# A change to a kernel

A Trainium2 kernel in raw Bass. Each change is traced through the code before it is run; then its result is given, and at the end why.

## The inputs

From the reference program:

~~~python
D_MODEL = 1024
BATCH = 1
SEQ = 256
DEPTH = 2
CHUNK = 64
Q_BLOCK = 128
MLA_HEADS = 8
MLA_NOPE = 64
MLA_ROPE = 32
MLA_V = 64
Q_LORA = 384
KV_LORA = 256
ROPE_THETA = 10000.0
SB_HEADS = 8
SB_DIM = 64
C_HEADS = 16
C_DIM = 64
LEFT_CHUNKS = 8
BAND = (LEFT_CHUNKS + 1) * CHUNK
REL_CLIP = 256
D_FF = -(-8 * D_MODEL // (3 * 256)) * 256
EVEN_IN = Q_LORA + KV_LORA + MLA_ROPE + 3 * SB_HEADS * SB_DIM
MIX_EVEN = MLA_HEADS * MLA_V + SB_HEADS * SB_DIM
MIX_ODD = C_HEADS * C_DIM
N_EVEN = (DEPTH + 1) // 2
N_ODD = DEPTH // 2
RMS_EPS = 1e-6
DEPTH_2 = 1
HEAD_DIM = 64
W_BR = D_MODEL // 2
N_BRANCH = 3
H_A = W_BR // HEAD_DIM
MOBA_BLOCK = 256
MOBA_TOPK = 3
MOBA_QCHUNK = 32
DIL_PAIRS = ((128, 1), (512, 4), (2048, 16))
N_DIL = len(DIL_PAIRS)
H_B = W_BR // HEAD_DIM
DIL_QCHUNK = 64
H_C = W_BR // HEAD_DIM
KV_C = 2
SWA_WINDOW = 128
N_BUCKETS = 32
REL_MAX_DIST = 2048
H_TOT = H_A + N_DIL * H_B + H_C
OFF_A = 0
OFF_B = H_A
OFF_C = H_A + N_DIL * H_B
EPS = 1e-6
def setup_inputs(seed=0):
    out = dict(first_inputs(seed))
    for name, value in second_inputs(seed + 1).items():
        if name != "x":
            out[name + "_2"] = value
    return out
def setup_inputs(seed=0):
    import zlib
    import numpy as np
    out = dict(_drawn_inputs(seed))
    spreads = {}
    factors = {'ev_g_cq': 8.0,
     'ev_g_ckv': 6.355,
     'od_rel_bias': 4.66,
     'ln_g_2': 8.0,
     'qk_g_2': 8.0,
     'sinks_2': 189.834,
     'rel_bias_2': 2.863}
    for name, (base, spread) in spreads.items():
        noise = np.random.default_rng([zlib.crc32(name.encode()), seed]).standard_normal(out[name].shape)
        drawn = base * np.exp(spread * noise) if base else spread * noise
        out[name] = __import__('jax').numpy.asarray(drawn.astype(out[name].dtype))
    for name, factor in factors.items():
        out[name] = (out[name] * factor).astype(out[name].dtype)
    return out
~~~

## The kernel

This version passes the check below. Parts that the changes do not touch are left out, as marked.

~~~python
import math
from contextlib import ExitStack
import numpy as np
import concourse.bass as bass
from concourse import mybir
P = 128
TB = 2
S = TB * P
D = 1024
KT = D // P
FF = 2816
FT = 256
# ... lines 13 to 15 left out
HD = 64
MLA_QK = 96
BR = 512
REL = 383
MASKED = -1e30
EPS = 1e-6
HEAD0 = (0, 8, 32)
STICK_TOP = 30.0 * HD ** 0.5
MIX0, CQ, CKV, FFN0, MIX1, FFN1, FINAL, LN2 = range(8)
# ... lines 25 to 31 stand in the diff
    def __init__(self):
        self.unit = 0
        self.slot = 0
        self.chunk = 0
        self.pair = 0
        self.turn = 0
        self.bank = 0
# ... lines 39 to 43 left out
def build_program(nc, x, w_in0, w_uq, w_ukv, w_out0, w_qkv, rel_band, w_out1, w_gate, w_up, w_down, g_final,
                  w_in2, sinks, w_branch, w_out2, gains_col, rel_tab, identity, strict_mask, chunk_mask, rope, dist_mask, out):
    f32, f32r = mybir.dt.float32, mybir.dt.float32r
    ALU, ACT, AX = mybir.AluOpType, mybir.ActivationFunctionType, mybir.AxisListType
    rel_rows = nc.dram_tensor("rel_rows", [40, REL], f32, kind="Internal").ap()
    class_rows = nc.dram_tensor("class_rows", [16, P - 1], f32, kind="Internal").ap()
    class_out_rows = [nc.dram_tensor(f"class_out_rows{i}", [S, BR], f32, kind="Internal").ap() for i in range(2)]
    stat_rows = [nc.dram_tensor(f"stat_rows{i}", [S, 16], f32, kind="Internal").ap() for i in range(2)]
    ctx = ExitStack()
    with ctx:
        def sb(name, shape, dt=f32):
            return ctx.enter_context(nc.sbuf_tensor(name, shape, dt))
        def sem(name):
            return ctx.enter_context(nc.semaphore(name))
        h = sb("h", [P, TB, D])
        uT_hi = sb("uT_hi", [P, KT, S], f32r)
        uT_lo = sb("uT_lo", [P, KT, S], f32r)
        oT_hi = sb("oT_hi", [P, KT, S], f32r)
        oT_lo = sb("oT_lo", [P, KT, S], f32r)
# ... lines 63 to 65 left out
        bias = sb("bias", [P, 4, 8, S])
# ... lines 67 to 82 left out
        negmax8 = sb("negmax8", [P, TB, 8])
        total8 = sb("total8", [P, TB, 8])
        negmax = sb("negmax", [P, TB, 40])
        total = sb("total", [P, TB, 40])
# ... lines 87 to 91 left out
        flat_bias = bias[:, :, :, :].rearrange("p a b c -> p (a b c)")
        flat_heads = heads[:, :, :, :].rearrange("p a b c -> p (a b c)")
        class_stats, stats = [bias[:, 3, 0, 128 + 64 * i:192 + 64 * i].rearrange("p (g b k h) -> p g b k h", g=2, b=TB, k=2)
# ... lines 95 to 103 left out
        keeps = [flat_bias[:, 768 * i:768 * i + 768].rearrange("p (j c) -> p j c", j=2) for i in range(2)]
        sticks = [flat_bias[:, 768 * i:768 * i + 768].rearrange("p (j c) -> p j c", j=2) for i in (2, 3)]
        kT_mla = flat_bias[:, 4352:6400].rearrange("p (t c) -> p t c", t=4)
        k_rot = flat_bias[:, 6400:6464].rearrange("p (b c) -> p b c", b=TB)
        cq = flat_bias[:, 6528:7296].rearrange("p (b c) -> p b c", b=TB)
        ckv = flat_bias[:, 7296:7808].rearrange("p (b c) -> p b c", b=TB)
        q_mla = flat_heads[:, 0:1536].rearrange("p (b n c) -> p b n c", b=TB, c=MLA_QK)
        k_mla = flat_heads[:, 1536:3072].rearrange("p (b n c) -> p b n c", b=TB, c=MLA_QK)
        v_mla = flat_heads[:, 3072:4096].rearrange("p (b c) -> p b c", b=TB)
        window_kvs = flat_bias[:, 5632:6144].rearrange("p (b c) -> p b c", b=TB)
# ... lines 114 to 120 stand in the diff
        rel_f = flat_heads[0:40, 0:REL]
        dist_m = flat_heads[0:40, 384:384 + REL]
        thin = flat_heads[0:40, 1024:1024 + HD]
        acc = [ctx.enter_context(nc.psum_tensor(f"acc{i}", [P, 512], f32)) for i in range(4)]
        pair_ps = ctx.enter_context(nc.psum_tensor("pair_ps", [P, 2, 512], f32))
# ... lines 126 to 128 left out
        pair_banks = [pair_ps[:, 0, :], pair_ps[:, 1, :]]
# ... lines 130 to 149 left out
        selector = bias[:, 2, 4:8, P:P + HD]
        v_tiles = [[qkv[:, 2, blk, :].rearrange("p (t c) -> p t c", t=4) for blk in range(TB)],
                   [bias[:, 2, 0:4, P:S], bias[:, 3, 3:7, P:S]]]
        def logit_tile(kind, t):
            return turn_ps if kind != "mla" and t % 2 else pair_ps
        def prob_tile(kind, t):
            return pair_ps if (kind == "last" and t % 2) or (kind, t) == ("band", 5) else turn_ps
# ... lines 157 to 166 left out
        def turned_probs(kind, t):
            return more_probs[kind][t % 2] if kind in more_probs and t % 4 > 1 else prT[:, t % 2, :, :]
# ... lines 169 to 187 left out
        turned = sem("turned")
        turned_hi = sem("turned_hi")
# ... lines 190 to 208 left out
        prT_act = sem("prT_act")
        prT_dve = sem("prT_dve")
# ... lines 211 to 223 left out
        band_full = sem("band_full")
        band_ready = sem("band_ready")
        bias_full = [sem(f"bias_full{i}") for i in range(5)]
# ... lines 227 to 244 left out
        def since(e, s, v):
            if isinstance(v, int) and v <= 0:
                return
# ... lines 248 to 253 stand in the diff
        @block.sync
        def _(sp):
            n = Ordinals()
            for blk in range(TB):
                sp.dma_start(h[:, blk, :], x[0].rearrange("(b p) c -> p b c", p=P)[:, blk, :]).then_inc(x_loaded[blk], 16)
            def load(parts):
                since(sp, lo_done, n.unit - (RING - 1))
                for dst, src in parts:
                    sp.dma_start(dst, src).then_inc(raw_full[n.slot], 32 // len(parts))
                n.next_unit()
            def rows(w, kt0, nkt, cols):
                return w[kt0 * P:(kt0 + nkt) * P, cols].rearrange("(k p) c -> p k c", p=P)
            def view(nkt, width):
                return w_raw[:, n.slot, 0:nkt * width].rearrange("p (k c) -> p k c", k=nkt)
            def chunk_units(w, nkt, cols, width):
                for kt0 in range(0, nkt, 4):
                    m = min(4, nkt - kt0)
                    load([(view(m, width), rows(w, kt0, m, cols))])
            def proj_units(w, order=(0, 2, 4, 6)):
                for kt0 in order:
                    load([(view(2, D), rows(w, kt0, 2, slice(0, D)))])
            def step_units(layer, c):
                for kt0 in (0, 4):
                    v = view(4, 2 * FT)
                    load([(v[:, :, 0:FT], rows(w_gate[layer], kt0, 4, bass.ds(c * FT, FT))),
                          (v[:, :, FT:2 * FT], rows(w_up[layer], kt0, 4, bass.ds(c * FT, FT)))])
            def down_unit(layer, c):
                src = w_down[layer][bass.ds(c * FT, FT), :].rearrange("(k p) c -> p k c", p=P)
                load([(view(2, D), src)])
# ... lines 283 to 298 left out
            def unit_in_parts(kt0, parts):
                v = view(4, 512)
                for k0, m, full in parts:
                    for i in range(2):
                        sp.dma_start(v[:, k0:k0 + m, 256 * i:256 * i + 256],
                                     rows(w_in0, kt0 + k0, m, bass.ds(672 + 512 * i, 256))).then_inc(full, 16)
# ... lines 305 to 326 left out
            with sp.Fori(0, 3) as g:
                n.unit = u0 + g * 6
                for i in range(3):
                    chunk_units(w_in2, KT, bass.ds(g * BR + (2048 + 1536 * i), BR), 512)
# ... lines 331 to 334 left out
            for c0 in (6656, 7936):
                chunk_units(w_in2, KT, slice(c0, c0 + 512), 512)
            for i in range(3):
                for half in range(2):
                    c0 = 8448 + D * i + 512 * half
                    chunk_units(w_in2, KT, slice(c0, c0 + 512), 512)
                    chunk_units(w_branch[i], 4, slice(512 * half, 512 * half + 512), 512)
            proj_units(w_out2)
            for i, (blk, half) in enumerate(quarters):
                c = slice(512 * half, 512 * half + 512)
                for j, part in enumerate([c] if i < 3 else last_parts):
                    sp.wait_ge(h_ready, 19 + i + j)
                    sp.dma_start(out[0].rearrange("(b p) c -> p b c", p=P)[:, blk, part], h[:, blk, part]).then_inc(stored, 16)
            sp.wait_ge(stored, 16 * 5)
        @block.gpsimd
        def _(pool):
            pool.memset(eps[:, :], EPS).then_inc(eps_set, 1)
            pool.memset(ones, 1.0).then_inc(eps_set, 1)
            pool.wait_ge(x_loaded[1], 16)
# ... lines 354 to 360 stand in the diff
            pool.wait_ge(tables, 32)
            for c0, c1, b0, b1 in bucket_runs():
                values = tab[:, b0:b1]
                if b1 - b0 == 1:
                    values = values.broadcast_to([40, c1 - c0])
                done = nc.gpsimd.tensor_tensor(rel_f[:, c0:c1], values, dist_m[:, c0:c1], ALU.add)
            done.then_inc(rel_ready, 1)
            pool.wait_ge(rel_ready, 1)
            nc.gpsimd.tensor_copy(thin, rel_f[:, P - 1:REL:4]).then_inc(thinned, 1)
            pool.dma_start(rel_rows[0:40, :], rel_f).then_inc(rel_stored, 16)
# ... lines 371 to 391 stand in the diff
                    pool.dma_start(bias[HD * b:HD * b + HD, g, :, 0:HD],
                                   bass.AP(class_rows.tensor, 8 * (g - 2) * (P - 1), [[1, HD], [P - 1, 8], [1, HD]]))\
                        .then_inc(bias_full[g], 16)
            nc.gpsimd.tensor_copy(selector.rearrange("p c (b i) -> p c b i", b=TB),
# ... lines 396 to 403 stand in the diff
                for b in range(2):
                    pool.dma_start(class_out_rows[i].rearrange("(i b m) c -> b i m c", b=2, m=2)[b],
                                   heads[HD * b:HD * b + HD, :, 32:40, :].rearrange("p m n d -> p m (n d)"))\
                        .then_inc(rows_stored, 16)
# ... lines 408 to 421 left out
        def _(pe):
            n = Ordinals()
            n.h, n.fresh, n.late = 0, None, None
            mm, transpose = nc.tensor.matmul, nc.tensor.transpose
# ... lines 426 to 429 left out
            def half_unit(o, x_hi, x_lo, kts, parts, blk, first, last, inside=None):
# ... lines 431 to 497 left out
            def chunk(x_hi, x_lo, nkt, width, x_kt=0, banks=acc[0:2], reads=0):
                for k0 in range(0, nkt, 4):
                    m = min(4, nkt - k0)
                    chunk_unit(x_hi, x_lo, range(x_kt + k0, x_kt + k0 + m), width, k0 == 0, k0 + m == nkt,
                               banks=banks, reads=reads)
            def proj_half(kts, blk, first, last, ahead=0):
# ... lines 504 to 507 left out
                for k, kt in enumerate(kts):
                    xh, xl = oT_hi[:, kt, tokens(blk)], oT_lo[:, kt, tokens(blk)]
                    for i, (xp, wp) in enumerate(((xh, wh), (xh, wl), (xl, wh))):
                        for half in range(2):
                            done = mm(acc[2 * blk + half][:, :], xp, wp[:, k, 512 * half:512 * half + 512],
                                      start=first and k == 0 and i == 0, stop=last and k == 1 and i == 2)
# ... lines 514 to 518 left out
            def proj_unit(kts, first, last):
                for blk in range(TB):
                    proj_half(kts, blk, first, last)
            def turn(tile, nkt, banks):
                for k in range(nkt):
                    for blk in range(TB):
                        c0 = (k % 2) * S + blk * P
                        done = transpose(banks[k // 2][:, c0:c0 + P], tile(k, blk), ident[:, :])
                    if k % 2 or k == nkt - 1:
                        done.then_inc(turned, 1)
                        n.bank = n.bank + 1
            def turn_part(norm, blk, part):
                for kt in range(4 * part, 4 * part + 4):
                    c0 = (kt % 2) * S + blk * P
# ... lines 533 to 544 stand in the diff
                    for bank, kt0, m in input_banks:
                        for k in range(m):
                            done = transpose(bank[:, S * k + P * blk:S * k + P * blk + P],
                                             h[:, blk, P * (kt0 + k):P * (kt0 + k) + P], ident[:, :])
# ... lines 549 to 552 left out
                keep_busy(2)
            def closing_unit(kt0, ahead=0, norm=None, low=None):
# ... lines 555 to 559 left out
                def columns(bank, blk, cols, first=False):
                    for k, kt in enumerate((kt0, kt0 + 1)):
                        xh, xl = oT_hi[:, kt, tokens(blk)], oT_lo[:, kt, tokens(blk)]
                        for j, (xp, wp) in enumerate(((xh, wh), (xh, wl), (xl, wh))):
                            if low is not None and (blk, k, j) == (0, 0, 2):
                                pe.wait_ge(turned_lo, low)
                            done = mm(bank, xp, wp[:, k, cols], start=first and k == 0 and j == 0, stop=k == 1 and j == 2)
# ... lines 567 to 577 left out
                if norm is None:
                    columns(acc[3][:, 0:256], 1, last_parts[0]).then_inc(proj_done, 1)
                    columns(turn_banks[0][:, 0:256], 1, last_parts[1], first=True).then_inc(unit_used, 1)
# ... lines 581 to 593 left out
            def turn_tokens(t, bank, keys=True):
                for i in range(4 if keys else 2):
                    src = qkv[:, i // 2, i % 2, P * (t % 4):P * (t % 4) + P]
                    done = transpose(bank[:, P * i:P * i + P], src, ident[:, :])
# ... lines 598 to 604 left out
            def logits(kind, t, pair0, turn0, keys_of=None):
                if kind == "last":
                    if t < 2:
                        pe.wait_ge(qkT_read, turn0 + (2, 4)[t])
                    if t == 2:
                        pe.wait_ge(prT_act, pair0 + 2)
                        pe.wait_ge(prT_dve, pair0 + 2)
                else:
                    pe.wait_ge(qkT_read, turn0 + (t + 1))
                    if kind in copied_ahead:
                        if t % 2 == 0:
                            since(pe, logit_read, pair0 + t - 1)
                        if t in copied_ahead[kind]:
                            pe.wait_ge(prT_act, pair0 + copied_ahead[kind][t])
                            pe.wait_ge(prT_dve, pair0 + copied_ahead[kind][t])
# ... lines 620 to 622 left out
                if kind == "mla":
                    for j in range(2):
                        q, k = [tile[0:MLA_QK, t, S * j:S * j + S] for tile in (qkT, kT_mla)]
                        mm(out[:, j, 0:128], q[:, 0:128], k[:, 0:128], start=True, stop=True)
                        done = mm(out[:, j, 128:384], q[:, 128:256], k, start=True, stop=True)
# ... lines 628 to 642 stand in the diff
                    pe.wait_ge(normed, pair0 + (t + 1) - 4)
                else:
                    pe.wait_ge(prob_done, pair0 + (t + 1))
                if kind == "last":
# ... lines 647 to 649 left out
                else:
                    since(pe, prT_act, pair0 + t)
                    since(pe, prT_dve, pair0 + t)
                for j in range(2):
                    for i in range(3):
                        done = transpose(prob_tile(kind, t)[:, j, P * i:P * i + P],
                                         probs_of(kind, t)[:, j, P * i:P * i + P], ident[:, :])
                done.then_inc(prT_done, 1)
            def value_columns(t, blk, c0, v_tile):
                if v_tile is None:
                    c0 = P + HD * (t % 4 // 2)
                    return window_kvs[:, blk, c0:c0 + HD]
                return v_tile[blk][:, c0 // P, c0 % P:c0 % P + HD]
            def values(kind, t, pair0, v_tile=v_tiles[0]):
                pe.wait_ge(prT_act, pair0 + (t + 1))
                pe.wait_ge(prT_dve, pair0 + (t + 1))
# ... lines 666 to 670 left out
                for blk in range(TB):
                    for j in range(2):
                        c0 = P * (t % 4) + HD * j
                        v = v_mla[:, blk, c0:c0 + HD] if kind == "mla" else value_columns(t, blk, c0, v_tile)
                        done = mm(bank[HD * j:HD * j + HD, P * blk:S], v,
                                  turned_probs(kind, t)[:, j, S * blk:S * blk + S - P * blk],
                                  start=blk == 0, stop=blk == 1, skip_group_check=True)
# ... lines 678 to 686 left out
            def class_logits(pair0, turn0):
                pe.wait_ge(qkT_read, turn0 + 4)
                for t in range(4):
                    for m in range(2):
                        for b in range(2):
                            c0 = HD * (2 * b + m)
                            for j in range(2):
                                q, k = [qkT[HD * j:HD * j + HD, t, S * i + c0:S * i + c0 + HD] for i in range(2)]
                                o0 = P * t + HD * m
                                done = mm(pair_ps[HD * b:HD * b + HD, j, o0:o0 + HD], q, k, start=True, stop=True,
                                          skip_group_check=True)
# ... lines 698 to 705 left out
            def class_values(pair0, v_tile):
                pe.wait_ge(prT_act, pair0 + 4)
                pe.wait_ge(prT_dve, pair0 + 4)
                pe.wait_ge(out_read, pair0)
                pe.wait_ge(out_copied, pair0 - 16)
                for t in range(4):
                    for j in range(2):
                        for b in range(2):
                            for m in range(2):
                                c0, o0 = P * t + HD * b, P * t + HD * j
                                done = mm(class_outs[m][HD * b:HD * b + HD, o0:o0 + HD],
                                          class_turned[HD * m:HD * m + HD, j, c0:c0 + HD],
                                          v_tile[b][HD * m:HD * m + HD, t, HD * j:HD * j + HD], start=True, stop=True,
                                          skip_group_check=True)
# ... lines 720 to 744 left out
            def first_turns(qk, pairs=None):
                if pairs is not None:
                    pe.wait_ge(prT_act, pairs)
                    pe.wait_ge(prT_dve, pairs)
# ... lines 749 to 820 left out
            def gates_and_attend(kind, qk, copied, closing):
# ... lines 822 to 837 left out
                def end(s):
                    if s == 0:
                        pe.wait_ge(prT_act, pair0)
                        pe.wait_ge(prT_dve, pair0)
# ... lines 842 to 876 left out
            def band_mixer():
# ... lines 878 to 910 left out
                output_piece(0, 0, 0, first=True).then_inc(unit_used, 1)
                probs(7)()
                output_piece(2, 1, 0)
                pe.wait_ge(prT_act, pair0 + 6)
                pe.wait_ge(prT_dve, pair0 + 6)
# ... lines 916 to 924 left out
            def first_mixer():
# ... lines 926 to 942 left out
                def all_turned():
                    pe.wait_ge(prT_act, 4)
                    pe.wait_ge(prT_dve, 4)
# ... lines 946 to 996 left out
                out_piece(0, 0, first=True).then_inc(unit_used, 1)
# ... lines 998 to 1126 left out
        def _(act):
# ... lines 1128 to 1140 left out
            def round_unit(ahead=2, width=UNIT):
# ... lines 1142 to 1144 left out
                activation(w_hi[:, slot, 0:width], w_raw[:, slot, 0:width], ACT.Copy).then_inc(hi_done, 1)
# ... lines 1146 to 1202 left out
            def copy_block(blk, copies):
# ... lines 1204 to 1207 left out
                for i, (dst, src, func, scale) in enumerate(copies):
                    done = activation(dst, src, func, scale=scale)
# ... lines 1210 to 1216 left out
            def plain(dst, width=512, banks=acc[0:2]):
                return lambda blk: [(dst(blk), banks[blk][:, 0:width], ACT.Copy, scale_of(blk))]
            def copy_pair(t, keys=True):
                bank = qk_banks[t]
                act.wait_ge(qkT_done, n.turn + 1)
                done = activation(qkT[:, t, 0:S], bank[:, 0:S], ACT.Copy, scale=g_now[:, 0:1])
                if keys:
                    done = activation(qkT[:, t, S:2 * S], bank[:, S:2 * S], ACT.Copy, scale=g_now[:, 1:2])
                done.then_inc(qkT_read, 1)
                n.turn = n.turn + 1
            def keep_odds(t):
# ... lines 1228 to 1231 left out
                link(activation(keep, odds, ACT.Ln, bias=1.0))
                activation(keep, keep, ACT.Exp, scale=-1.0).then_inc(keep_done, 1)
            def exponentiate(kind, t, pair0, head0):
                act.wait_ge(max_done, pair0 + (t + 1) - 4)
                pr = probs_of(kind, t)
                for blk in range(TB):
                    cols = key_cols(blk)[0]
                    for j in range(2):
                        head = slice(2 * (t % 4) + j, 2 * (t % 4) + j + 1)
                        done = activation(pr[:, j, cols], pr[:, j, cols], ACT.Exp,
                                          bias=negmax8[:, blk, head], accum_out=total8[:, blk, head])
# ... lines 1243 to 1249 stand in the diff
            def round_two(kind, t, pair0, kt0):
                act.wait_ge(out_done, pair0 + (t + 2))
                activation(oT_hi[:, kt0 + t:kt0 + t + 2, :].rearrange("p k t -> p (k t)"), two_outs(kind, t), ACT.Copy)\
                    .then_inc(out_hi, 2)
            def project(chunks, early=0):
                s = 0
                later = None
                for done in chunks:
                    for _ in range(2):
                        if s >= early:
# ... lines 1260 to 1263 left out
                        if 2 <= s:
                            activation(parted(oT_hi, s - 2), in_turn(uT_hi, s - 2).bitcast(f32), ACT.Copy).then_inc(parted_hi, 1)
                        s += 1
                    later = done()
            def copy_outputs(half, pair0, outs):
                act.wait_ge(out_done, pair0 + 2 * (half + 1))
                activation(outs[half], acc[3][:, :].rearrange("p (t c) -> p t c", t=2), ACT.Copy).then_inc(out_copied, 2)
            def class_exponentials(j, pair0):
                act.wait_ge(max_done, pair0 + 2 * (j + 1) - 4)
                for t in range(4):
                    for m in range(2):
                        head = slice(2 * t + j, 2 * t + j + 1)
                        pr = class_probs[:, j, t, m, :]
                        done = activation(pr, pr, ACT.Exp, bias=negmax8[:, m, head], accum_out=total8[:, m, head])
                done.then_inc(prob_done, 2)
            def copy_class_probs(pair0):
                act.wait_ge(prT_done, pair0 + 2)
                activation(class_turned[:, 0, :], turn_ps[:, 0, :], ACT.Copy).then_inc(prT_act, 4)
            def copy_class_outputs(pair0):
                act.wait_ge(out_done, pair0 + 4)
                since(act, rows_stored, 8 * (pair0 - 24))
                activation(sorted_outs[0], class_outs[0][:, :], ACT.Copy).then_inc(out_copied, 4)
# ... lines 1286 to 1352 left out
            def gates_and_attend(chunks, kind, head0, gains, after_gates, branch_turned):
# ... lines 1354 to 1359 left out
                def first():
# ... lines 1361 to 1387 left out
            def heads_copy(half):
                def run(blk):
                    dst = qkv[:, 0:2, blk, 256 * half:256 * half + 256]
# ... lines 1391 to 1395 left out
            def turned_copy(dst, bank):
                act.wait_ge(qkT_done, n.turn + 1)
                activation(dst, bank[0:dst.shape[0], :], ACT.Copy).then_inc(qkT_read, 1)
# ... lines 1399 to 1470 left out
            def first_mixer():
# ... lines 1472 to 1481 left out
                def ukv_copy(i):
                    def run(blk):
                        src = acc[blk][:, :].rearrange("p (n c) -> p n c", c=128)
# ... lines 1485 to 1657 left out
            def part_of(unit, k0, m, full, hi):
                c = slice(512 * k0, 512 * (k0 + m))
                act.wait_ge(full, 32)
                activation(w_hi[:, unit, c], w_raw[:, unit, c], ACT.Copy).then_inc(hi, 1)
# ... lines 1662 to 1708 left out
            u0, c0, p0, t0, local0, base0 = n.unit, n.chunk, n.pair, n.turn, n.raw_local, n.raw_base
            own0, s0, q0, r0 = own[0], n.sums, n.squares, n.roots
# ... lines 1711 to 1771 left out
        def _(dve):
# ... lines 1773 to 1849 left out
            def maxima(kind, t, pair0, head0, bias_of):
# ... lines 1851 to 1854 left out
                for blk in range(TB):
                    cols, mask_cols = key_cols(blk)
                    done = v.scalar_tensor_tensor(pr[:, :, cols][:, :, ::-1],
                                                  logit_tile(kind, t)[:, :, cols][:, :, ::-1], scale,
                                                  bias_of(t, mask_cols), ALU.mult, ALU.add)
                done.then_inc(logit_read, 1)
                dve.wait_ge(logit_read, pair0 + (t + 1))
                for blk in range(TB):
                    done = v.tensor_reduce(negmax8[:, blk, 2 * (t % 4):2 * (t % 4) + 2], pr[:, :, key_cols(blk)[0]],
                                           op=ALU.max, axis=AX.X, negate=True)
                done.then_inc(max_done, 1)
            def class_maxima(pair0, table):
                dve.wait_ge(logit_done, pair0 + 4)
                dve.wait_ge(prT_done, pair0)
                for j in range(2):
                    for m in range(2):
                        done = v.scalar_tensor_tensor(class_probs[:, j, :, m, ::-1],
                                                      pair_ps[:, j, :].rearrange("p (t m k) -> p t m k", t=4, m=2)[:, :, m, ::-1],
                                                      HD ** -0.5, table[:, j:8:2, 0:HD], ALU.mult, ALU.add)
                    done.then_inc(logit_read, 2)
                for j in range(2):
                    dve.wait_ge(logit_read, pair0 + 2 * (j + 1))
                    v.tensor_reduce(negmax8[:, :, j:8:2].rearrange("p m t -> p t m"), class_probs[:, j, :, :, :],
                                    op=ALU.max, axis=AX.X, negate=True).then_inc(max_done, 2)
            def copy_class_probs(pair0):
                dve.wait_ge(prT_done, pair0 + 4)
                v.tensor_copy(class_turned[:, 1, :], turn_ps[:, 1, :]).then_inc(prT_dve, 4)
            def stick_odds(t):
                pr = logit[:, t % 3, :, :]
                dve.wait_ge(logit_done, t + 1)
                since(dve, prT_done, t - 2)
# ... lines 1886 to 1892 stand in the diff
                dve.wait_ge(keep_done, t + 1)
                for blk in range(TB):
                    cols = key_cols(blk)[0]
                    width = cols.stop - cols.start
                    for j in range(2):
                        done = v.tensor_tensor_scan(sticks[t % 2][:, j, cols][:, ::-1], keeps[t % 2][:, j, cols][:, ::-1],
                                                    ones[:, 0:width], 1.0, ALU.mult, ALU.mult)
                link(done)
            def stick_weights(t):
                pr = logit[:, t % 3, :, :]
# ... lines 1903 to 1909 stand in the diff
                for blk in range(TB):
                    for j in range(2):
                        pr = probs_of(kind, t)[:, j, key_cols(blk)[0]]
                        done = v.tensor_scalar_mul(pr, pr, rtotal[:, t % 2, blk, j:j + 1])
                done.then_inc(normed, 1)
            def outputs(kind, t, pair0, kt0):
                dve.wait_ge(out_hi, pair0 + (t + 1))
                v.tensor_tensor(oT_lo[:, kt0 + t, :], out_bank(kind, t)[:, 0:S],
# ... lines 1918 to 1930 left out
                v.tensor_copy(sorted_outs[1], class_outs[1][:, :]).then_inc(out_read, 4)
            def keep_sums(head0):
                if head0 in (16, 24):
                    i = head0 // 8 - 2
# ... lines 1935 to 1942 stand in the diff
                    return bias[:, 2 + t // 4, 2 * (t % 4):2 * (t % 4) + 2, back(cols)]
                def tops(t):
                    maxima("band", t, pair0, None, table)
                def norm(t):
                    normalise("band", t, pair0)
                def probs(t):
                    copy_probs(t, pair0, "band")
                def outs(t):
# ... lines 1951 to 1957 stand in the diff
                slot_step()
                norm(1)
                probs(0)
                slot_step()
# ... lines 1962 to 2004 left out
            def project_and_attend(kind, head0, bias_of, sums, norms_of):
# ... lines 2006 to 2018 left out
                if head0 == 0:
                    dve.wait_ge(scale_sorted, 1)
                    for i in range(4):
                        rows, blk = slice(32 * i, 32 * i + 32), i % 2
# ... lines 2023 to 2110 left out
            def first_mixer():
# ... lines 2112 to 2124 left out
                dve.wait_ge(consts, CONSTS)
# ... lines 2126 to 2225 left out
            def part_of(unit, k0, m, hi, count, lo):
                c = slice(512 * k0, 512 * (k0 + m))
                dve.wait_ge(hi, count)
# ... lines 2229 to 2254 left out
            def table(slot):
                return lambda t, cols: bias[:, slot, 2 * t:2 * t + 2, back(cols)]
# ... lines 2257 to 2265 left out
                v.scalar_tensor_tensor(h[:, blk, :], h[:, blk, :], norms[:, FINAL, 2, blk:blk + 1],
                                       gain, ALU.mult, ALU.mult).then_inc(h_ready, 1)
            slot_step()
# ... lines 2269 to 2275 stand in the diff
            def swish_gate(i):
                n.exps += 1
                dve.wait_ge(gate_exp, n.exps)
                v.tensor_tensor(swish[:, i, :, :], swish[:, i, :, :], square[:, :, :], ALU.mult)\
                    .then_inc(swish_done, 1)
            def window_keys():
# ... lines 2282 to 2290 left out
                def spread(group, r0, count):
                    c0 = HD * (4 * group + r0)
                    return v.tensor_tensor(
                        qkv[:, 1, :, c0:c0 + HD * count].rearrange("p b (r d) -> p b r d", d=HD),
                        window_kvs[:, :, HD * group:HD * group + HD].unsqueeze(2).broadcast_to([P, TB, count, HD]),
                        scale[:, :, group:group + 1].unsqueeze(3).broadcast_to([P, TB, count, HD]), ALU.mult)
# ... lines 2297 to 2299 left out
            project_and_attend_classes(24, bias[:, 3, :, :], head_sums, head_norm, lambda: swish_gate(0), window_keys)
            def nm(group):
                if group in (2, 3):
                    return stats[:, group - 2, :, 0, :]
                return negmax[:, :, 8 * group:8 * group + 8]
            def tot(group):
                if group in (2, 3):
                    return stats[:, group - 2, :, 1, :]
                return total[:, :, 8 * group:8 * group + 8]
            cb = [comb[:, i, :, :] for i in range(8)]
            sinks_b = sink[:, :].unsqueeze(1).broadcast_to([P, TB, 8])
# ... lines 2311 to 2352 left out
            def window_over_total():
                dve.wait_ge(comb_a, 2)
                link(v.tensor_tensor(cb[4], cb[5], tot(4), ALU.mult))
                link(v.tensor_tensor(cb[4], cb[4], cb[6], ALU.add))
                link(v.reciprocal(cb[4], cb[4]))
# ... lines 2358 to 2364 stand in the diff
                if i:
                    split_banks(oT_hi, oT_lo, 4 * (i % 2), 4, turn_banks)
                for half in range(2):
                    step = 2 * i + half
# ... lines 2369 to 2404 left out
def bucket_runs():
    bucket = distance_buckets()
    first = P - 1
# ... lines 2408 to 2432 left out
def gain_columns(g_mix, g_ffn, g_ln2, g_cq, g_ckv, qk_g, g_final):
    heads = np.concatenate([qk_g, qk_g], 1)
    rows = [g.reshape(-1, P) for g in (g_mix, g_ffn, g_ln2, g_cq, g_ckv, heads, g_final)]
    return np.ascontiguousarray(np.concatenate(rows, 0).T)
def kernel(**inputs):
# ... lines 2438 to 2441 left out
    first = {"w_in0": "ev_w_in", "w_uq": "ev_w_uq", "w_ukv": "ev_w_ukv",
# ... lines 2443 to 2460 left out
~~~

## The check

Each version is built for the chip and then run in the instruction-level simulator with its race detector on. The run must end, and the outputs must be finite and agree with the reference within bounds. A version can fail by a data race, a semaphore race, a deadlock, NaN or inf, wrong values, a read of memory that it has not written, or a refusal by the build. The simulator fills memory that was never written with NaN and refuses most reads of bytes that still belong to an earlier tile.

## Change 1, to the kernel above

~~~diff
--- before.py
+++ after.py
@@ -25,7 +25,7 @@
 GAIN_COL = {MIX0: 0, MIX1: 8, FFN0: 16, FFN1: 24, LN2: 32, CQ: 40, CKV: 43, FINAL: 51}
 QK_COL = 45
 GAIN_ROWS = GAIN_COL[FINAL] + 8
-CONSTS = 4 * 16
+CONSTS = 6 * 16
 LN_EXP_TABLES = 6
 FFN_UNITS = (18, 18 + 3 * NF + 16)
 class Ordinals:
@@ -114,7 +114,7 @@
         swish = flat_bias[:, 2048:5120].rearrange("p (i b c) -> p i b c", i=3, b=TB)
         branch_out = flat_logit[:, 0:1024].rearrange("p (b c) -> p b c", b=TB)
         rot_t = flat_heads[:, 4096:4608].rearrange("p (b n c) -> p b n c", b=TB, c=32)
-        m_strict = flat_heads[:, 4608:4864]
+        m_strict = [flat_heads[:, 4608:4864], flat_bias[:, 7808:8064]]
         head_outs = [heads[:, 0:TB, 32 + 4 * i:36 + 4 * i, :].rearrange("p t n d -> p t (n d)") for i in range(2)]
         window_outs = [flat_bias[:, c0:c0 + 2 * S].rearrange("p (t c) -> p t c", t=2) for c0 in (5120, 6400)]
         ones = flat_heads[:, 4864:5120]
@@ -248,6 +248,10 @@
             e.wait_ge(s, v)
         def key_cols(blk):
             return (slice(0, 128), slice(128, 256)) if blk == 0 else (slice(128, 384), slice(0, 256))
+        def of_pairs(x, odd):
+            return x.rearrange("p (u t j) c -> p u t j c", u=2, t=2)[:, :, odd]
+        def exchanged(x):
+            return x.rearrange("p (i h c) -> p i h c", i=3, h=2)
         def back(cols):
             return slice(S - cols.stop, S - cols.start)
         block = ctx.enter_context(nc.Block())
@@ -354,7 +358,8 @@
             for dst, src in ((tab[:, :], rel_tab), (dist_m, dist_mask)):
                 pool.dma_start(dst, src).then_inc(tables, 16)
             pool.wait_ge(raw_full[1], 32)
-            for dst, src in ((m_strict[:, :], strict_mask),
+            for dst, src in ((m_strict[0], strict_mask), (m_strict[1][0:HD, :], strict_mask[HD:P, :]),
+                             (m_strict[1][HD:P, :], strict_mask[0:HD, :]),
                              (m_chunk[:, :], chunk_mask), (cs[:, :, :, :], rope),
                              (sink[:, :], sinks.partition_broadcast(P))):
                 pool.dma_start(dst, src).then_inc(consts, 16)
@@ -371,21 +376,29 @@
             pool.dma_start(class_rows[:, 0:HD - 1], rel_f[16:32, 0:HD - 1]).then_inc(rel_stored, 16)
             pool.wait_ge(thinned, 1)
             pool.dma_start(class_rows[:, HD - 1:P - 1], thin[16:32, :]).then_inc(rel_stored, 16)
-            def windows(rows, first, width, count):
-                return bass.AP(rows.tensor, first, [[1, P], [width, count], [1, S]])
+            def load_tables(dst, rows, first, width, full):
+                def part(p0, q0, count, head):
+                    src = bass.AP(rows.tensor, first + head * width + q0, [[1, count], [width, 2], [1, S]])
+                    pool.dma_start(dst[p0:p0 + count, head:head + 2, :], src).then_inc(full, 16)
+                for head in (0, 4):
+                    part(0, 0, P, head)
+                    for b in range(2):
+                        part(HD * b, HD * (1 - b), HD, head + 2)
             pool.wait_ge(h_ready, 4)
             for g in range(2):
                 pool.wait_ge(unit_used, FFN_UNITS[0] + 2 + 8 * g)
-                pool.dma_start(bias[:, 2 + g, :, :], windows(rel_band, 256 - (P - 1) + 8 * g * 513, 513, 8))\
-                    .then_inc(band_full, 16)
-            pool.wait_ge(band_full, 32)
-            pool.memset(bias[0:64, 2:4, :, 0:64].rearrange("p a b c -> p (a b) c"), MASKED).then_inc(band_ready, 1)
+                load_tables(bias[:, 2 + g, :, :], rel_band, 256 - (P - 1) + 8 * g * 513, 513, band_full)
+            pool.wait_ge(band_full, 192)
+            for g in range(2):
+                for t in range(2):
+                    early = of_pairs(bias[HD * t:HD * t + HD, 2 + g, :, 0:HD], t)
+                    pool.memset(early, MASKED).then_inc(band_ready, 1)
             pool.wait_ge(rel_stored, 16 * 3)
             pool.wait_ge(h_ready, 12)
             pool.dma_start(gain, g_final.partition_broadcast(P)).then_inc(gain_full, 16)
             for g in range(2):
                 pool.wait_ge(unit_used, FFN_UNITS[1] + 2 + 7 * g)
-                pool.dma_start(bias[:, g, :, :], windows(rel_rows, 8 * g * REL, REL, 8)).then_inc(bias_full[g], 16)
+                load_tables(bias[:, g, :, :], rel_rows, 8 * g * REL, REL, bias_full[g])
             for g in range(2, 4):
                 pool.wait_ge(unit_used, FFN_UNITS[1] + 2 + 7 * g)
                 for b in range(2):
@@ -396,8 +409,8 @@
                                   ident[:, :].rearrange("p (i c) -> p c i", c=4).unsqueeze(2).broadcast_to([P, 4, TB, 32]))\
                 .then_inc(selector_full, 1)
             pool.wait_ge(max_done, 16)
-            pool.dma_start(bias[:, 0, :, :], windows(rel_rows, 32 * REL, REL, 8)).then_inc(bias_full[4], 16)
-            pool.wait_ge(bias_full[4], 16)
+            load_tables(bias[:, 0, :, :], rel_rows, 32 * REL, REL, bias_full[4])
+            pool.wait_ge(bias_full[4], 96)
             for i in range(2):
                 pool.wait_ge(out_copied, 12 + 4 * i)
                 pool.wait_ge(out_read, 28 + 4 * i)
@@ -533,12 +546,12 @@
                     done = transpose(stream_banks[norm][kt // 2][:, c0:c0 + P], h[:, blk, P * kt:P * kt + P], ident[:, :])
                     if blk == 1 and kt % 2:
                         done.then_inc(turned, 1)
-            def keep_busy(times):
+            def keep_busy(times, out=acc[3][:, 0:P]):
                 for _ in range(times):
-                    mm(acc[3][:, 0:P], ones[:, 0:P], ones[:, 0:P], start=True, stop=True)
+                    mm(out, ones[:, 0:P], ones[:, 0:P], start=True, stop=True)
             def turn_input():
                 pe.wait_ge(eps_set, 2)
-                keep_busy(8)
+                keep_busy(8, pair_ps[:, 0, S:S + P])
                 pe.wait_ge(ident_full, 16)
                 for blk in range(TB):
                     pe.wait_ge(x_loaded[blk], 16)
@@ -628,15 +641,16 @@
                     done.then_inc(logit_done, 1)
                     return
                 for blk in range(TB):
-                    cols = key_cols(blk)[0]
+                    c0 = key_cols(blk)[0].start
                     for half in range(2):
                         rows = slice(HD * half, HD * half + HD)
-                        q0 = P * blk + HD * half
+                        q0 = P * blk + HD * ((half + t) % 2)
+                        k0 = 0
                         for j in range(2):
                             q = qkT[HD * j:HD * j + HD, t % 4, 0:S]
                             k = qkT[HD * j:HD * j + HD, t % 4 if keys_of is None else keys_of, S:2 * S]
-                            done = mm(out[rows, j, cols], q[:, q0:q0 + HD], k[:, 0:P * blk + P], start=True, stop=True,
-                                      skip_group_check=True)
+                            done = mm(out[rows, j, c0 + k0:c0 + q0 + HD], q[:, q0:q0 + HD], k[:, k0:q0 + HD],
+                                      start=True, stop=True, skip_group_check=True)
                 done.then_inc(logit_done, 1)
             def turn_probs(kind, t, pair0):
                 if kind == "mla" or kind == "band":
@@ -1243,7 +1257,10 @@
                 done.then_inc(prob_done, 1)
             def copy_probs(t, pair0, kind):
                 act.wait_ge(prT_done, pair0 + (t + 1))
-                activation(turned_probs(kind, t)[:, 0, :], prob_tile(kind, t)[:, 0, 0:384], ACT.Copy).then_inc(prT_act, 1)
+                dst, src = turned_probs(kind, t)[:, 0, :], prob_tile(kind, t)[:, 0, 0:384]
+                if kind != "mla" and t % 2:
+                    dst, src = exchanged(dst), exchanged(src)[:, :, ::-1, :]
+                activation(dst, src, ACT.Copy).then_inc(prT_act, 1)
             def round_outputs(kind, t, pair0, kt0):
                 act.wait_ge(out_done, pair0 + (t + 1))
                 activation(oT_hi[:, kt0 + t, :], out_bank(kind, t)[:, 0:S], ACT.Copy).then_inc(out_hi, 1)
@@ -1886,7 +1903,7 @@
                 for blk in range(TB):
                     cols, mask_cols = key_cols(blk)
                     done = v.scalar_tensor_tensor(pr[:, :, cols], logit_tile("sb", t)[:, :, cols], STICK_TOP,
-                                                  m_strict[:, mask_cols].unsqueeze(1).broadcast_to(
+                                                  m_strict[t % 2][:, mask_cols].unsqueeze(1).broadcast_to(
                                                       [P, 2, mask_cols.stop - mask_cols.start]), ALU.min, ALU.add)
                 done.then_inc(logit_read, 1)
             def stick_left(t):
@@ -1903,7 +1920,10 @@
                 v.tensor_tensor(pr, pr, sticks[t % 2], ALU.mult).then_inc(prob_done, 1)
             def copy_probs(t, pair0, kind):
                 dve.wait_ge(prT_done, pair0 + (t + 1))
-                v.tensor_copy(turned_probs(kind, t)[:, 1, :], prob_tile(kind, t)[:, 1, 0:384]).then_inc(prT_dve, 1)
+                dst, src = turned_probs(kind, t)[:, 1, :], prob_tile(kind, t)[:, 1, 0:384]
+                if kind != "mla" and t % 2:
+                    dst, src = exchanged(dst), exchanged(src)[:, :, ::-1, :]
+                v.tensor_copy(dst, src).then_inc(prT_dve, 1)
             def normalise(kind, t, pair0):
                 dve.wait_ge(prob_done, pair0 + (t + 1))
                 link(v.reciprocal(rtotal[:, t % 2, :, :], total8[:, :, 2 * (t % 4):2 * (t % 4) + 2]))
@@ -1935,8 +1955,12 @@
                     v.tensor_copy(class_stats[:, i, :, 0, :], negmax8[:, :, :])
                     v.tensor_copy(class_stats[:, i, :, 1, :], total8[:, :, :]).then_inc(class_kept, 1)
                     return
-                v.tensor_copy(negmax[:, :, bass.ds(head0, 8)], negmax8[:, :, :])
-                v.tensor_copy(total[:, :, bass.ds(head0, 8)], total8[:, :, :])
+                for kept, x in ((negmax, negmax8), (total, total8)):
+                    dst, src = [y.rearrange("p b (u t j) -> p b u t j", u=2, t=2)
+                                for y in (kept[:, :, head0:head0 + 8], x[:, :, :])]
+                    v.tensor_copy(dst[:, :, :, 0], src[:, :, :, 0])
+                    for b in range(2):
+                        v.tensor_copy(dst[HD * b:HD * b + HD, :, :, 1], src[HD * (1 - b):HD * (1 - b) + HD, :, :, 1])
             def band_mixer():
                 pair0 = n.pair
                 def table(t, cols):
@@ -1951,7 +1975,7 @@
                     two_outputs("band", t, pair0, 0)
                 for _ in range(4):
                     slot_step()
-                dve.wait_ge(band_ready, 1)
+                dve.wait_ge(band_ready, 4)
                 tops(0)
                 tops(1)
                 norm(0)
@@ -2269,7 +2293,7 @@
             row_scales(LN2, D, times=FINAL)
             project({1: head_sums, 3: head_sums}, after_unit={2: head_norm(0), 4: head_norm(1)}, early=1)
             for g in range(4):
-                dve.wait_ge(bias_full[g], 16 if g < 2 else 32)
+                dve.wait_ge(bias_full[g], 96 if g < 2 else 32)
             for g in range(2):
                 project_and_attend("last", g * 8, table(g), head_sums, head_norm)
             project_and_attend_classes(16, bias[:, 2, :, :], head_sums, head_norm)
@@ -2358,7 +2382,7 @@
                 link(v.tensor_tensor(cb[5], cb[5], cb[4], ALU.mult))
                 scaled(4, cb[5])
                 gate_branch(2, 4)
-            dve.wait_ge(bias_full[4], 16)
+            dve.wait_ge(bias_full[4], 96)
             gates_and_attend("last", 32, table(0), full_over_total, swish_gate, first_gate, dilation_weights,
                              lambda: split_banks(oT_hi, oT_lo, 0, 4, pair_banks))
             for i in range(3):
~~~

### Trace

1. The hunks in order.
- `CONSTS` 64→96.
- `m_strict` becomes a list: heads columns 4608:4864 and flat_bias 7808:8064.
- New view helpers `of_pairs` and `exchanged`.
- The constants load gains two half-tile DMAs.
- `load_tables` replaces `windows` for `rel_band`, `rel_rows` and the slot 0 reload, on `band_full`, `bias_full[0]`, `[1]` and `[4]`.
- Four memsets on `band_ready` instead of one.
- `keep_busy` takes an output; `turn_input` warms into `pair_ps[:, 0, 256:384]`.
- `logits` changes query rows for odd t and shortens the key range.
- Both `copy_probs` swap 64-column halves for odd t.
- `stick_odds` picks a mask by parity.
- `keep_sums` unswaps rows.
- DVE waits change to 4, 96 and 96.

2. Constant count. DMAs on `consts`: m_strict[0], two halves of m_strict[1], m_chunk, cs, sink. That is six, 96 in all, and `CONSTS = 6 * 16`. The full total is awaited, so a partial sum from several DMAs in flight cannot satisfy it.

3. Table count. `load_tables` runs head 0 and 4; each issues one 128-row part and two 64-row parts, so 6 DMAs and 96. Band: two loads, 192, and `pool.wait_ge(band_full, 192)` matches. `bias_full[g]` for g<2 is 96; g=2,3 still issue two class DMAs each, 32; `bias_full[4]` is 96 on both pool and DVE. `band_ready` gets 2·2 = 4 against `wait_ge(band_ready, 4)`.

4. Table contents. Head 0: dst rows 0:128, heads 0:2, source q0=0. Head+2=2: b=0 puts query offset 64 in rows 0:64; b=1 puts offset 0 in rows 64:128. Heads 4:6 and 6:8 repeat this. Pair t owns heads 2t and 2t+1, so odd pairs are the swapped ones. Largest rel_rows index in a row: 64+63+255 = 382 < 383. Every destination keeps the partition in dim 0, as the Trainium skill's DMA page demands.

5. Logit rows. Even t, half 0, blk 0: q0=0, rows 0:64, keys 0:64, columns 0:64. Half 1: q0=64, rows 64:128, keys 0:128. Odd t: half 0 has q0=64, half 1 has q0=0. Blk 1: c0=128; q0=128 gives columns 128:320 and q0=192 gives 128:384. Lengths match on both sides: c0+q0+64−c0 = q0+64 keys. This is the same permutation as the tables.

6. Are the skipped columns truly masked? Skipped: columns 64:128 and 320:384 of the early-query rows. In band, the column `back` maps to is 255−k', so table columns 0:64 are exactly keys 64:127 (blk 0) or 192:255 (blk 1). The memset with t=0 covers rows 0:64 of even pairs, and t=1 covers rows 64:128 of odd pairs through `[:, :, odd]`. For "last", `dist_m` carries the future mask through the same index function. For sb, strict mask rows are swapped in m_strict[1]. Finite stale data times scale plus −1e30 stays at −1e30, so exp gives 0. Sb first takes min with STICK_TOP, then adds the mask.

7. Could the skipped columns hold never-written PSUM? `maxima` and `stick_odds` read all of `key_cols`, so this is the real risk. The first user is sb (its waits are `logit_done, t + 1` with no pair base), t=0 in pair_ps, t=1 in turn_ps. The warm-up now writes `pair_ps[:, 0, 256:384]` on all 128 partitions. The remaining columns depend on `input_banks`, whose definition is left out. An input bank with m=1 would fill columns 0:256 only, which would explain the new warm-up target; coverage of pair bank 1 and the turn banks is not visible. Later phases have transposed probabilities (0:384, both j) in turn_ps, and `mla` writes pair_ps 0:384 whole. The stale writers seen are PE writes ahead of `logit_done`, and the Trainium skill says matmuls complete in program order, so no unordered read appears there.

8. Does the warm-up disturb anything? It runs after `pe.wait_ge(eps_set, 2)`, so `ones` is written. It precedes every transpose on the same engine. Its start flag clears has_written bits of bank 0, but no accumulation group is open there. `keep_busy(2)` keeps acc[3].

9. Transposed probabilities. For odd t, row p of a block is query p xor 64, so transposed columns come in swapped halves. `exchanged` splits 384 into 3×2×64 and reverses h of the source, so columns 0:64 receive 64:128 in each of the three 128-column pieces. Both ACT (j=0) and DVE (j=1) do it. Mla is excluded and its logits keep the natural rows. The operands have three free dimensions, the PSUM side is a read, and one PSUM input is used. `values` then reads natural query order. The classes use their own copies and their own logits, both unchanged.

10. Row statistics. Exp bias, total8 and `normalise` all act in the same swapped rows. `keep_sums` for groups 0, 1, 4 writes natural order: u,t,j views of 8 heads; t=0 copied straight; t=1 rows 0:64 from 64:128 and the reverse. Each copy has a single tensor input, so the two-input quadrant hazard of the Trainium skill's VectorE page does not arise; output and input start at 0 or 64. Destinations are disjoint. Visible callers pass literal `g * 8`, 16, 24 and 32, so the plain slice is valid where `bass.ds` stood. The early return keeps classes out. Sources were already read at this point, and a later ACT rewrite of total8 follows a later `max_done`, raised behind these copies in the DVE queue.

11. m_strict[1] storage. Columns 7808:8064 begin where `ckv` ends (7296:7808) and stay under 8192. `v_tiles[1]` covers `bias[:, 3, 3:7, P:S]`, including 7808:7936, and band slot 3 covers everything, yet band loads wait for `h_ready` 4 and FFN units, past the first mixer. v_tiles[1] belongs to groups later still. Lines 95 to 103 could hold another view there; they are left out and nothing printed collides.

12. Slot 0 reload. `pool.wait_ge(max_done, 16)` still precedes it, and its six DMAs cover all 128 rows of each of the 8 heads. No row is left from the former table.

13. Weighing. Counts, permutation, masks, copies and kept sums agree with one another. The riskiest new access is the DVE read of columns 64:128 and 320:384 that `logits` no longer writes; the warm-up into `pair_ps[:, 0, S:S + P]` closes part of it, and the masks neutralise any finite content. The rest sits in omitted bank lists, where a gap would give NaN or an unwritten read. The forecast is a pass.

Verdict before the run: it passes the check (chance of passing: 80 in 100).

### Result

The version passed the check.

## Why change 1 passed

A near version failed with a data race:

~~~text
PsumBankConflict: PSUM bank conflict (core 0): Activation READ(pair_ps) and the earlier PE WRITE(pair_ps) both use PSUM bank 4, partitions 0-31, and nothing orders them: the earlier instruction is PE instruction #26 and engine Activation is only synchronized with PE instructions through #18.
Prior Instruction I-543 :  PE Matmult out=[dt.float32@pair_ps_set+256:[[1024, 128], [1, 128]]] in=[dt.float32@heads_set+4864:[[5120, 128], [1, 128]], dt.float32@heads_set+4864:[[5120, 128], [1, 128]]] start_tensor_calc=True stop_tensor_calc=True tile_size=(128, 128) tile_position=(0, 0) 
[cut]
~~~

From that version to this one:

~~~diff
--- before.py
+++ after.py
@@ -547,10 +547,10 @@
                     if blk == 1 and kt % 2:
                         done.then_inc(turned, 1)
-            def keep_busy(times):
+            def keep_busy(times, out=acc[3][:, 0:P]):
                 for _ in range(times):
-                    mm(pair_ps[:, 0, S:S + P], ones[:, 0:P], ones[:, 0:P], start=True, stop=True)
+                    mm(out, ones[:, 0:P], ones[:, 0:P], start=True, stop=True)
             def turn_input():
                 pe.wait_ge(eps_set, 2)
-                keep_busy(8)
+                keep_busy(8, pair_ps[:, 0, S:S + P])
                 pe.wait_ge(ident_full, 16)
                 for blk in range(TB):
~~~

The change lets `logits` skip columns 64:128 and 320:384 of the early-query rows, while DVE still reads the full `key_cols` ranges. In band, the printed memsets of `MASKED` add -1e30 to any finite content there; the contents of `strict_mask` and `dist_mask`, which serve sb and "last", are not printed. The eight warm-up matmuls now write `pair_ps[:, 0, S:S + P]`, columns 256:384 of that bank on all 128 partitions, likely so that the skipped columns hold written data at the first read; no run shows the version without it.

That warm-up had to move without moving the other use of `keep_busy`. In the near version the body itself names `pair_ps[:, 0, S:S + P]`, so `keep_busy(2)`, issued after the input transposes, also writes bank 4. The message shows that write, `pair_ps_set+256` from `heads_set+4864` (`ones`), as PE instruction #26, while Activation, which reads `pair_ps`, is synchronized only through #18. The pair is likely one of the two late matmuls against ACT's read of the turned input.

Here `def keep_busy(times, out=acc[3][:, 0:P])` keeps the later call in acc[3], and only `keep_busy(8, pair_ps[:, 0, S:S + P])`, ahead of the transposes, touches bank 4. The rule, from the message and the PSUM page, is that two engines on one bank and quadrant need an order even at disjoint columns.

On a chip. No chip run of this version is shown, and a pass in the simulator leaves that open.

The trace in hindsight. The forecast was right. Step 8 held the decisive fact, "`keep_busy(2)` keeps acc[3]", but gave it as a remark and raised no bank conflict with ACT's reads of `pair_ps`; step 13 named the unwritten columns as the main risk instead. Step 6 is right on the band columns: with k' the mask column of `key_cols` (128 + key in blk 0, the key itself in blk 1), `back` and the reversed read give table column 255−k', so table columns 0:64 are keys 64:127 (blk 0) or 192:255 (blk 1). For "sb" and "last" it rests on the contents of `strict_mask` and `dist_mask`, which are not printed. Step 7 rested on the omitted `input_banks`, and step 11 on omitted views; the pass settles, for the simulator, that no unwritten read arises there and that no overlap there leads to a race report or to values out of bounds.

To carry over. When a helper's PSUM output is moved to another bank, check every call of that helper against other engines' reads of the new bank and quadrant, since disjoint columns do not remove the conflict.
